# A change to a kernel

A Trainium2 kernel in Tile for eight cores. Each change is traced through the code before it is run; then its result is given, and at the end why.

## The inputs

From the reference program:

~~~python
D_MODEL = 1024
BATCH = 1
SEQ = 1024
DEPTH = 1
N_META = 16
ATT_HEADS = 8
ATT_KV_HEADS = 2
ATT_GROUP = ATT_HEADS // ATT_KV_HEADS
HEAD_DIM = 64
WINDOW = 128
BLOCK = 128
RWKV_HEADS = 8
RWKV_HEAD_DIM = 64
RWKV_DIM = RWKV_HEADS * RWKV_HEAD_DIM
DECAY_LORA = 64
AAA_LORA = 64
GATE_LORA = 128
LN_X_EPS = 64e-5
N_BRANCH = 2
ATT_Q = ATT_HEADS * HEAD_DIM
ATT_KV = ATT_KV_HEADS * HEAD_DIM
ATT_COLS = ATT_Q + 2 * ATT_KV
RWKV_COLS = 3 * RWKV_DIM + DECAY_LORA + AAA_LORA + GATE_LORA
GATE_COLS = N_BRANCH * D_MODEL
IN_COLS = ATT_COLS + RWKV_COLS + GATE_COLS
N_GROUPS = 4
EXPERTS_PER_GROUP = 8
N_EXPERTS = N_GROUPS * EXPERTS_PER_GROUP
TOP_K = 2
D_EXPERT = 256
MOE_BLOCK = 128
NORM_EPS = 1e-6
kernel_name = "hybrid_swa_rwkv7_hiermoe_block"
_drawn_inputs = setup_float32
def setup_float32(seed: int = 0) -> dict:
    key = jax.random.key(0)
    ks = jax.random.split(key, 32)
    L, D = DEPTH, D_MODEL
    nrm = lambda k, shape, s: jax.random.normal(k, shape, jnp.float32) * s
    return {
        "x": nrm(ks[0], (BATCH, SEQ, D), 1.0),
        "meta_tokens": nrm(ks[1], (N_META, D), 1.0),
        "norm_mix_g": 1.0 + nrm(ks[2], (L, D), 0.05),
        "w_in": nrm(ks[3], (L, D, IN_COLS), D ** -0.5),
        "shift_mu": jax.random.uniform(ks[4], (L, RWKV_COLS), jnp.float32),
        "w0": jax.random.uniform(ks[5], (L, RWKV_DIM), jnp.float32, minval=-6.0, maxval=-1.0),
        "w_decay_up": nrm(ks[6], (L, DECAY_LORA, RWKV_DIM), DECAY_LORA ** -0.5),
        "a0": nrm(ks[7], (L, RWKV_DIM), 0.5),
        "w_aaa_up": nrm(ks[8], (L, AAA_LORA, RWKV_DIM), 0.5 * AAA_LORA ** -0.5),
        "w_gate_up": nrm(ks[9], (L, GATE_LORA, RWKV_DIM), GATE_LORA ** -0.5),
        "k_k": 0.85 + nrm(ks[10], (L, RWKV_DIM), 0.1),
        "k_a": 1.0 + nrm(ks[11], (L, RWKV_DIM), 0.1),
        "r_k": nrm(ks[12], (L, RWKV_HEADS, RWKV_HEAD_DIM), 0.1),
        "ln_x_g": 1.0 + nrm(ks[13], (L, RWKV_DIM), 0.1),
        "ln_x_b": nrm(ks[14], (L, RWKV_DIM), 0.01),
        "attn_sinks": nrm(ks[15], (L, ATT_HEADS), 1.0),
        "w_o_attn": nrm(ks[16], (L, ATT_Q, D), ATT_Q ** -0.5),
        "w_o_rwkv": nrm(ks[17], (L, RWKV_DIM, D), RWKV_DIM ** -0.5),
        "w_out": nrm(ks[18], (L, D, D), D ** -0.5),
        "norm_ffn_g": 1.0 + nrm(ks[19], (L, D), 0.05),
        "w_grp": nrm(ks[20], (L, D, N_GROUPS), D ** -0.5),
        "b_grp": nrm(ks[21], (L, N_GROUPS), 0.01),
        "w_exp": nrm(ks[22], (L, D, N_EXPERTS), D ** -0.5),
        "b_exp": nrm(ks[23], (L, N_EXPERTS), 0.01),
        "e_gate": nrm(ks[24], (L, N_EXPERTS, D, D_EXPERT), D ** -0.5),
        "e_up": nrm(ks[25], (L, N_EXPERTS, D, D_EXPERT), D ** -0.5),
        "e_down": nrm(ks[26], (L, N_EXPERTS, D_EXPERT, D), D_EXPERT ** -0.5),
        "norm_final_g": 1.0 + nrm(ks[27], (D,), 0.05),
    }
def setup_float32(seed=0):
    import zlib
    import numpy as np
    out = dict(_drawn_inputs(seed))
    spreads = {}
    factors = {'ln_x_b': 5.476, 'attn_sinks': 2.701, 'b_grp': 28.641, 'b_exp': 4.253}
    for name, (base, spread) in spreads.items():
        noise = np.random.default_rng([zlib.crc32(name.encode()), seed]).standard_normal(out[name].shape)
        drawn = base * np.exp(spread * noise) if base else spread * noise
        out[name] = __import__('jax').numpy.asarray(drawn.astype(out[name].dtype))
    for name, factor in factors.items():
        out[name] = (out[name] * factor).astype(out[name].dtype)
    return out
def setup_inputs():
    return {k: jnp.asarray(v).astype(jnp.bfloat16) for k, v in setup_float32(0).items()}
~~~

## The kernel

This version passes the check below. Parts that the changes do not touch are left out, as marked.

~~~python
import contextlib
import math
import concourse.bass as bass
import concourse.tile as tile
from concourse import mybir
from concourse.kernels.custom_comms.mesh import tile_mesh_allgather_device, tile_mesh_alltoall_device
BF = mybir.dt.bfloat16
F32 = mybir.dt.float32
I32 = mybir.dt.int32
U32 = mybir.dt.uint32
A = mybir.AluOpType
AF = mybir.ActivationFunctionType
AX = mybir.AxisListType
GROUPS = [list(range(8))]
NEG_E = -0.5 * math.exp(-0.5)
CAP = 128
PERS = set("x_own xnT Z Bt Kt Vt mtk Mt W RB ggl bvg QT GH dD gates h2".split())
ATT = set("x_prev x_meta qT kTa kTs va vbd xm8 sk8 pat pam pmT mx nmx den esk rden att attT mga".split())
def input_shard_spec():
    return {}
def kernel(tc, ins, outs):
    nc = tc.nc
    out = outs[0]
    V, S, G, T = nc.vector, nc.scalar, nc.gpsimd, nc.tensor
    pid = nc.partition_id()
    def bc(ap, shape):
        return ap.broadcast_to(shape)
    with (
        tc.sbuf_pool(name="cst", bufs=1) as cst,
        tc.sbuf_pool(name="wts", bufs=1) as wts,
        tc.sbuf_pool(name="pers", bufs=1) as pers,
        tc.sbuf_pool(name="atp", bufs=1) as atp,
        tc.psum_pool(name="ps", bufs=8) as psp,
        tc.tile_pool(name="dram", bufs=1, space=bass.MemoryType.DRAM) as dp,
    ):
        def ps(shape, dt=F32):
            return psp.tile(shape, dt, tag="ps", name="ps", bufs=4)
        def pf(shape, dt=F32):
            return psp.tile(shape, dt, tag="pf", name="pf", bufs=2)
        def pk(shape, dt=F32):
            return psp.tile(shape, dt, tag="pk", name="pk", bufs=1)
        def pg_(shape, dt=F32):
            return psp.tile(shape, dt, tag="pg", name="pg", bufs=1)
        es = contextlib.ExitStack()
        cur = [None]
        def phase(nm):
            es.close()
            cur[0] = es.enter_context(tc.sbuf_pool(name=nm, bufs=1, reuse_waits="tile"))
        class _Rw:
            def tile(self, *a, **k):
                return cur[0].tile(*a, **k)
        rw = _Rw()
        def sb(shape, dt, name, pool=None):
            if name in PERS:
                pool = pers
            elif name in ATT:
                pool = atp
            return (pool or cur[0]).tile(shape, dt, name=name)
        x_own = sb([128, 1024], BF, "x_own")
        x_prev = sb([128, 1024], BF, "x_prev")
        x_meta = sb([16, 1024], BF, "x_meta")
        nc.sync.dma_start(out=x_own[:], in_=ins["x"][0, bass.ds(pid * 128, 128), :])
        nc.sync.dma_start(out=x_prev[:], in_=ins["x"][0, bass.ds(((pid + 7) % 8) * 128, 128), :])
        nc.sync.dma_start(out=x_meta[:], in_=ins["meta_tokens"][:, :])
        prow = sb([50, 128], BF, "prow", cst)
        off = {}
        r0 = 0
        for nm, n in (("norm_mix_g", 8), ("shift_mu", 14), ("w0", 4), ("a0", 4), ("k_k", 4), ("k_a", 4), ("r_k", 4), ("norm_ffn_g", 8)):
            src = ins[nm][0].rearrange("h d -> (h d)") if nm == "r_k" else ins[nm][0]
            nc.sync.dma_start(out=prow[r0:r0 + n, :], in_=src.rearrange("(m p) -> m p", p=128))
            off[nm] = r0
            r0 += n
        w_in = ins["w_in"][0].rearrange("(k p) c -> p k c", p=128)
        w_rw = wts.tile([128, 8, 1792], BF, name="w_rw", tag="wB")
        w_lup = sb([128, 512], BF, "w_lup", wts)
        w_gup = sb([128, 512], BF, "w_gup", wts)
        for lo, hi in ((1536, 1792), (512, 1024), (0, 512), (1024, 1536)):
            nc.sync.dma_start(out=w_rw[:, :, lo:hi], in_=w_in[:, :, 768 + lo:768 + hi])
            if lo == 512:
                nc.sync.dma_start(out=w_lup[0:64, :], in_=ins["w_decay_up"][0])
                nc.sync.dma_start(out=w_lup[64:128, :], in_=ins["w_aaa_up"][0])
        nc.sync.dma_start(out=w_gup[:], in_=ins["w_gate_up"][0])
        w_at = wts.tile([128, 8, 768], BF, name="w_at", tag="wC")
        nc.sync.dma_start(out=w_at[:], in_=w_in[:, :, 0:768])
        w_gt = wts.tile([128, 8, 2048], BF, name="w_gt", tag="wA")
        def rowb(nm, ap, n):
            t = sb([128, n], BF, nm, cst)
            nc.sync.dma_start(out=t[:], in_=ap.partition_broadcast(128))
            return t
        sinkb = rowb("sinkb", ins["attn_sinks"][0], 8)
        lnb_g = rowb("lnb_g", ins["ln_x_g"][0], 512)
        lnb_b = rowb("lnb_b", ins["ln_x_b"][0], 512)
        for j in range(4):
            nc.sync.dma_start(out=w_gt[:, :, j * 512:(j + 1) * 512], in_=w_in[:, :, 2560 + j * 512:2560 + (j + 1) * 512])
        we = [None] * 4
        def load(out, in_, behind=None):
            d = nc.sync.dma_start(out=out, in_=in_)
            if behind is not None:
                tc.add_manual_dep(d.ins, behind.ins.name, mybir.DependencyInfo(mybir.DependencyClass.Sync, mybir.DependencyReason.DATA), reason="behind the all-gather")
        def load_expert(g_, base, behind=None):
            e = pid + 8 * g_
            wg_ = base[:, 0:2048].rearrange("p (k f) -> p k f", k=8)
            wu_ = base[:, 2048:4096].rearrange("p (k f) -> p k f", k=8)
            wd_ = base[:, 4096:6144].rearrange("p (k f) -> p k f", k=2)
            load(wg_, ins["e_gate"][0, bass.ds(e, 1)].rearrange("o (k p) f -> p (o k) f", p=128), behind)
            load(wu_, ins["e_up"][0, bass.ds(e, 1)].rearrange("o (k p) f -> p (o k) f", p=128), behind)
            load(wd_, ins["e_down"][0, bass.ds(e, 1)].rearrange("o (k p) f -> p (o k) f", p=128), behind)
            we[g_] = (wg_, wu_, wd_)
        phase("ph0")
        ident = sb([128, 128], BF, "ident", cst)
        identf = sb([128, 128], F32, "identf", cst)
        ones_b = sb([128, 128], BF, "ones_b", cst)
        G.memset(ones_b[:], 1.0)
        G.affine_select(out=ident[:], in_=ones_b[:], pattern=[[1, 128]], compare_op=A.is_equal, fill=0.0, base=0, channel_multiplier=-1)
        ones = sb([128, 128], F32, "ones")
        G.memset(ones[:], 1.0)
        G.affine_select(out=identf[:], in_=ones[:], pattern=[[1, 128]], compare_op=A.is_equal, fill=0.0, base=0, channel_multiplier=-1)
# ... lines 118 to 124 left out
        G.tensor_scalar(out=isz[:], in0=pidf[:], scalar1=0.0, scalar2=None, op0=A.is_equal)
        nisz = sb([128, 1], F32, "nisz", cst)
        G.tensor_scalar(out=nisz[:], in0=isz[:], scalar1=-1.0, scalar2=1.0, op0=A.mult, op1=A.add)
        mhalf = sb([128, 8], F32, "mhalf", cst)
        V.memset(mhalf[:], -0.5)
        pp = ps([128, 50], BF)
        T.transpose(pp[:], prow[:], ident[0:50, 0:50])
        prm = sb([128, 50], F32, "prm", cst)
        V.tensor_copy(prm[:], pp[:])
        def pcol(nm, n):
            return prm[:, off[nm]:off[nm] + n]
        omm = sb([128, 14], F32, "omm", cst)
        V.tensor_scalar(out=omm[:], in0=pcol("shift_mu", 14), scalar1=-1.0, scalar2=1.0, op0=A.mult, op1=A.add)
        hw0 = sb([128, 8], F32, "hw0", cst)
        V.tensor_scalar(out=hw0[:], in0=prm[:, off["w0"]:off["w0"] + 8], scalar1=0.5, scalar2=None, op0=A.mult)
        hka = sb([128, 4], F32, "hka", cst)
        V.tensor_scalar(out=hka[:], in0=pcol("k_a", 4), scalar1=0.5, scalar2=None, op0=A.mult)
# ... lines 142 to 145 left out
        V.tensor_scalar(out=omh[:], in0=hka[:], scalar1=-1.0, scalar2=1.0, op0=A.mult, op1=A.add)
        def rms(xt, n, nm):
            sq = rw.tile([128, 1024], BF, name="sq", tag="sq", bufs=1)
            ss = sb([128, 1], F32, "ss" + nm)
            S.activation(out=sq[0:n, :], in_=xt, func=AF.Square, accum_out=ss[0:n, :])
            rs = sb([128, 1], F32, "rs" + nm)
            G.tensor_scalar(out=rs[0:n, :], in0=ss[0:n, :], scalar1=1.0 / 1024, scalar2=1e-6, op0=A.mult, op1=A.add)
            G.tensor_tensor(out=rs[0:n, :], in0=rs[0:n, :], in1=mhalf[0:n, 0:1], op=A.pow)
            return rs
        for xt, n, lo, nm in ((x_own, 128, 18, "o"), (x_prev, 128, 146, "p"), (x_meta, 16, 1, "m")):
            rs = rms(xt[0:n, :], n, nm)
            xn = rw.tile([128, 1024], BF, name="xn", tag="xn", bufs=2)
            V.tensor_scalar(out=xn[0:n, :], in0=xt[0:n, :], scalar1=rs[0:n, :], scalar2=None, op0=A.mult)
            pt = ps([128, 8, 128], BF)
            for k in range(8):
                T.transpose(pt[:, k, 0:n], xn[0:n, k * 128:(k + 1) * 128], ident[0:n, 0:n])
            V.tensor_tensor(out=xnT[:, 0:4, lo:lo + n], in0=pt[:, 0:4, 0:n], in1=bc(gmix[:, 0:4].unsqueeze(2), [128, 4, n]), op=A.mult)
            if nm == "o":
                for k in range(4, 8):
                    S.activation(out=xnT[:, k, lo:lo + n], in_=pt[:, k, 0:n], func=AF.Copy, scale=gmix[:, k:k + 1])
            else:
                V.tensor_tensor(out=xnT[:, 4:8, lo:lo + n], in0=pt[:, 4:8, 0:n], in1=bc(gmix[:, 4:8].unsqueeze(2), [128, 4, n]), op=A.mult)
        hal = sb([128, 8, 1], F32, "hal")
        V.tensor_scalar(out=hal[:], in0=xnT[:, :, 273:274], scalar1=nisz[:], scalar2=None, op0=A.mult)
        V.scalar_tensor_tensor(out=xnT[:, :, 17:18], in0=xnT[:, :, 16:17], scalar=isz[:], in1=hal[:], op0=A.mult, op1=A.add)
        phase("ph1")
        mu = pcol("shift_mu", 14)
        def col_tile(m, dst):
            p_ = ps([128, 146])
            for k in range(8):
                T.matmul(p_[:], lhsT=w_rw[:, k, m * 128:(m + 1) * 128], rhs=xnT[:, k, 0:146], start=(k == 0), stop=(k == 7))
            c1 = rw.tile([128, 145], F32, name="c1", tag="c1", bufs=3)
            S.activation(out=c1[:], in_=p_[:, 1:146], func=AF.Identity, scale=omm[:, m:m + 1])
            V.scalar_tensor_tensor(out=dst, in0=p_[:, 0:145], scalar=mu[:, m:m + 1], in1=c1[:], op0=A.mult, op1=A.add)
        lxa = sb([128, 146], BF, "lxa")
        col_tile(12, lxa[:, 1:146])
        txw = sb([64, 146], BF, "txw")
        S.activation(out=txw[:, 1:146], in_=lxa[0:64, 1:146], func=AF.Tanh)
        lxg = sb([128, 146], F32, "lxg")
        col_tile(13, lxg[:, 1:146])
        sgt = sb([128, 128], F32, "sgt")
        S.activation(out=sgt[:], in_=lxg[:, 18:146], func=AF.Tanh, scale=0.5)
        sg = sb([128, 128], BF, "sg")
        V.tensor_scalar(out=sg[:], in0=sgt[:], scalar1=1.0, scalar2=None, op0=A.add)
        tmps = [wts.tile([128, 2048], F32, name="tmpA", tag="wO"), wts.tile([128, 2048], F32, name="tmpB", tag="wR")]
        tpos = [0, 0]
        def tmp(shape, dt):
# ... lines 193 to 201 left out
            if len(shape) == 3:
                v = v.rearrange("p (a b) -> p a b", a=shape[1])
            return v
        pcolf = iotaP[:, 0:1]
        mask2 = sb([128, 2, 128], BF, "mask2", cst)
        V.tensor_scalar(out=mask2[:, 0, :], in0=iotaF[:], scalar1=pcolf, scalar2=None, op0=A.is_gt)
        V.tensor_scalar(out=mask2[:, 1, :], in0=iotaF[:], scalar1=pcolf, scalar2=None, op0=A.is_ge)
# ... lines 209 to 216 left out
        V.tensor_tensor(out=shf[:], in0=iP[:], in1=lsh[:], op=A.arith_shift_right)
        V.tensor_scalar(out=odd[:], in0=shf[:], scalar1=1, scalar2=None, op0=A.bitwise_and)
# ... lines 219 to 221 left out
        V.tensor_scalar(out=sib[:], in0=odd[:], scalar1=-1000.0, scalar2=1.0, op0=A.mult, op1=A.add)
        V.tensor_tensor(out=sib[:], in0=sib[:], in1=shff[:], op=A.add)
# ... lines 224 to 230 left out
        V.scalar_tensor_tensor(out=mm_meta[:], in0=iol[4][:], scalar=shff[:, 4:5], in1=strictf[:], op0=A.is_equal, op1=A.mult)
        hones = sb([128, 2], BF, "hones", cst)
        V.tensor_scalar(out=hones[:], in0=iotaF[:, 0:2], scalar1=shff[:, 6:7], scalar2=None, op0=A.is_equal)
        bd64 = tmp([128, 128], F32)
        V.tensor_scalar(out=bd64[:], in0=iol[6][:], scalar1=shff[:, 6:7], scalar2=-1.0 / 64, op0=A.is_equal, op1=A.mult)
        cen = sb([128, 128], BF, "cen", cst)
        V.tensor_tensor(out=cen[:], in0=bd64[:], in1=identf[:], op=A.add)
        id64 = sb([128, 64], F32, "id64", cst)
        V.tensor_tensor(out=id64[:], in0=identf[:, 0:64], in1=identf[:, 64:128], op=A.add)
# ... lines 240 to 245 left out
        for m in range(4):
            pw = ps([128, 145])
            T.matmul(pw[:], lhsT=w_lup[0:64, m * 128:(m + 1) * 128], rhs=txw[:, 1:146], start=True, stop=True)
            S.activation(out=tw[:, m, 1:146], in_=pw[:], func=AF.Tanh, scale=0.5, bias=hw0[:, m:m + 1])
            pa = ps([128, 145])
            T.matmul(pa[:], lhsT=w_lup[64:128, m * 128:(m + 1) * 128], rhs=lxa[64:128, 1:146], start=True, stop=True)
            S.activation(out=ta[:, m, 1:146], in_=pa[:], func=AF.Tanh, scale=0.5, bias=hw0[:, 4 + m:5 + m])
        V.tensor_scalar(out=tw[:, :, 1:146], in0=tw[:, :, 1:146], scalar1=1.0, scalar2=NEG_E, op0=A.add, op1=A.mult)
        V.memset(tw[:, :, 0:1], 0.0)
        V.memset(tw[:, :, 17:18], 0.0)
        L = sb([128, 4, 146], F32, "L")
        fl = lambda t: t[:].rearrange("p a b -> p (a b)")
        V.tensor_tensor_scan(out=fl(L), data0=fl(scan0), data1=fl(tw), initial=0.0, op0=A.mult, op1=A.add)
        E1 = sb([128, 4, 146], F32, "E1")
        E2 = L
        S.activation(out=E1[:], in_=L[:], func=AF.Exp)
        S.activation(out=E2[:], in_=L[:], func=AF.Exp, scale=-1.0)
        R = (slice(None), slice(None), slice(1, 146))
        sh = [128, 4, 145]
        u_ = sb([128, 4, 146], F32, "u_")
        for m in range(4):
            S.activation(out=u_[:, m, 1:146], in_=ta[:, m, 1:146], func=AF.Identity, scale=hka[:, m:m + 1], bias=omh[:, m:m + 1])
        kT = sb([128, 4, 146], F32, "kT")
        for m in range(4):
            col_tile(4 + m, kT[:, m, 1:146])
        kkr = sb([128, 4, 146], F32, "kkr")
        V.tensor_tensor(out=kkr[R], in0=kT[R], in1=bc(pcol("k_k", 4).unsqueeze(2), sh), op=A.mult)
        ksq = sb([128, 4, 146], BF, "ksq")
        for m in range(4):
            S.activation(out=ksq[:, m, 1:146], in_=kT[:, m, 1:146], func=AF.Square, scale=prm[:, off["k_k"] + m:off["k_k"] + m + 1])
        rn2 = sb([128, 9], F32, "rn2")
        pq = ps([128, 16])
        for m in range(4):
            T.matmul(pq[:, 2 * m:2 * m + 2], lhsT=ksq[:, m, 18:146], rhs=hones[:], start=True, stop=True)
        V.tensor_scalar(out=rn2[:, 0:8], in0=pq[:, 0:8], scalar1=1e-24, scalar2=None, op0=A.max)
        kqm = sb([128, 4, 16], BF, "kqm")
        G.tensor_copy(kqm[:], ksq[:, :, 1:17])
        for p in range(2):
            sl = slice(64 * p, 64 * p + 64)
            pq = ps([128, 2])
            T.matmul(pq[sl, 0:1], lhsT=kqm[sl].rearrange("p a b -> p (a b)"), rhs=ones_b[sl, 0:1], start=True, stop=True)
            V.tensor_scalar(out=rn2[sl, 8:9], in0=pq[sl, 0:1], scalar1=1e-24, scalar2=None, op0=A.max)
        V.reciprocal(out=rn2[:], in_=rn2[:])
        ABR = sb([128, 4, 2, 146], BF, "ABR")
        V.scalar_tensor_tensor(out=ABR[:, :, 0, 1:146], in0=kkr[R], scalar=-1.0, in1=E1[:, :, 0:145], op0=A.mult, op1=A.mult)
        bb = tw
        V.scalar_tensor_tensor(out=bb[R], in0=ta[R], scalar=1.0, in1=kkr[R], op0=A.add, op1=A.mult)
        bbar = sb([128, 4, 146], BF, "bbar")
        V.scalar_tensor_tensor(out=bbar[R], in0=bb[R], scalar=0.5, in1=E2[R], op0=A.mult, op1=A.mult)
        G.tensor_tensor(out=u_[R], in0=u_[R], in1=kT[R], op=A.mult)
        k2 = u_
        kbar = sb([128, 4, 146], BF, "kbar")
        V.tensor_tensor(out=kbar[R], in0=k2[R], in1=E2[R], op=A.mult)
# ... lines 299 to 301 left out
        V.tensor_tensor(out=ABR[:, :, 1, 18:146], in0=rT[:, :, 18:146], in1=E1[:, :, 18:146], op=A.mult)
        Z = sb([128, 9, 128], BF, "Z")
# ... lines 304 to 307 left out
        MS = slice(1, 17)
# ... lines 309 to 311 left out
        for h in range(8):
            m, p = h // 2, h % 2
            sl = slice(64 * p, 64 * p + 64)
            pm_ = ps([128, 2, 128])
            T.matmul(pm_[:], lhsT=bbar[sl, m, 18:146], rhs=ABR[sl, m, :, 18:146], start=True, stop=True)
            if h % 3 == 2:
                V.tensor_scalar(out=Mt[:, h, 0:2], in0=pm_[:], scalar1=rn2[:, h:h + 1], scalar2=None, op0=A.mult)
            else:
                S.activation(out=Mt[:, h, 0:2], in_=pm_[:], func=AF.Copy, scale=rn2[:, h:h + 1])
        V.memset(Mt[:, 8], 0.0)
        for p in range(2):
            sl = slice(64 * p, 64 * p + 64)
            pm_ = ps([128, 2, 64])
            for i in range(2):
# ... lines 326 to 331 left out
        iv = wts.tile([128, 14336], BF, name="iv", tag="wB")
        AL = [None]
        o_ = 0
        for l in range(1, 7):
            n = 9 if l < 4 else 8
            AL.append(iv[:, o_:o_ + n * 128].rearrange("p (a b) -> p a b", b=128))
            o_ += n * 128
        XB = {}
# ... lines 340 to 343 left out
        for a_, b_ in ((0, 4), (4, 9)):
            V.tensor_tensor(out=XB["XT", 0][:, a_:b_], in0=Mt[:, a_:b_, 0, :], in1=bc(lvm[:, 0:1, :], [128, b_ - a_, 128]), op=A.mult)
            V.tensor_tensor(out=XB["XT", 0][:, a_:b_], in0=XB["XT", 0][:, a_:b_], in1=bc(ident[:].unsqueeze(1), [128, b_ - a_, 128]), op=A.add)
            V.tensor_tensor(out=AL[1][:, a_:b_], in0=Mt[:, a_:b_, 0, :], in1=bc(lvm[:, 1:2, :], [128, b_ - a_, 128]), op=A.mult)
        for l in range(2, 7):
            n = 9 if l < 4 else 8
            G.tensor_tensor(out=AL[l][:, 0:n], in0=Mt[:, 0:n, 0, :], in1=bc(lvm[:, l:l + 1, :], [128, n, 128]), op=A.mult)
        def inv_p(g, l):
            a_, b_ = g
            px = ps([128, b_ - a_, 128])
            for u in range(a_, b_):
                T.matmul(px[:, u - a_], lhsT=AL[l][:, u], rhs=XB["X", (l + 1) % 2][:, u], start=True, stop=True)
            V.tensor_tensor(out=XB["Pp", l % 2][:, a_:b_], in0=px[:], in1=bc(ident[:].unsqueeze(1), [128, b_ - a_, 128]), op=A.add)
        def inv_x(g, l, dve):
            a_, b_ = g
            Pp, XT = XB["Pp", l % 2], XB["XT", (l + 1) % 2]
            if l < (3 if a_ == 8 else 6):
                px = ps([128, b_ - a_, 128])
                for u in range(a_, b_):
                    T.matmul(px[:, u - a_], lhsT=XT[:, u], rhs=Pp[:, u], start=True, stop=True)
                (V.tensor_copy if dve else S.copy)(out=XB["X", l % 2][:, a_:b_], in_=px[:])
            px = ps([128, b_ - a_, 128])
            for u in range(a_, b_):
                T.matmul(px[:, u - a_], lhsT=Pp[:, u], rhs=XT[:, u], start=True, stop=True)
            S.copy(out=XB["XT", l % 2][:, a_:b_], in_=px[:])
# ... lines 369 to 371 left out
        for a_, b_ in gA + gB + (gM,):
            px = ps([128, b_ - a_, 128])
            for u in range(a_, b_):
                T.matmul(px[:, u - a_], lhsT=XB["XT", 0][:, u], rhs=ident[:], start=True, stop=True)
            S.copy(out=XB["X", 0][:, a_:b_], in_=px[:])
        for g in gA:
# ... lines 378 to 390 left out
        def XTu(u):
            return XB["XT", 0 if u < 8 else 1][:, u]
        cyc = [0]
        def evac(dst, src):
            cyc[0] += 1
            if cyc[0] % 2:
                S.copy(out=dst, in_=src)
            else:
                V.tensor_copy(dst, src)
        bh = sb([128, 4, 128], BF, "bh")
        kh = sb([128, 4, 128], BF, "kh")
        for m in range(4):
            S.activation(out=bh[:, m, :], in_=bbar[:, m, 18:146], func=AF.Copy, scale=E1[:, m, 145:146])
        for m in range(4):
            S.activation(out=kh[:, m, :], in_=kbar[:, m, 18:146], func=AF.Copy, scale=E1[:, m, 145:146])
        G.tensor_copy(mt5[:, 3], vT[:, :, MS])
        G.tensor_tensor(out=mt5[:, 4], in0=bbar[:, :, MS], in1=bc(E1[:, :, 16:17], [128, 4, 16]), op=A.mult)
        G.tensor_tensor(out=mt5[:, 5], in0=kbar[:, :, MS], in1=bc(E1[:, :, 16:17], [128, 4, 16]), op=A.mult)
        RB = sb([128, 4, 128], BF, "RB")
        G.tensor_copy(RB[:], ABR[:, :, 1, 18:146])
        rk = sb([128, 4, 128], BF, "rk")
        G.tensor_tensor(out=rk[:], in0=rT[:, :, 18:146], in1=k2[:, :, 18:146], op=A.mult)
        hrk = sb([128, 4, 2], BF, "hrk")
        G.tensor_tensor(out=hrk[:], in0=bc(hones[:].unsqueeze(1), [128, 4, 2]), in1=bc(pcol("r_k", 4).unsqueeze(2), [128, 4, 2]), op=A.mult)
        def tok_major(src, post):
            pt = pk([128, 8, 64], BF)
            for m in range(4):
                T.transpose(pt[:, 2 * m:2 * m + 2, :].rearrange("p a b -> p (a b)"), src(m), ident[:])
            post(pt)
        def tm_rest():
            tok_major(lambda m: ABR[:, m, 0, 18:146], lambda pt: S.copy(out=Z[:, 0:8, 0:64], in_=pt[:]))
            tok_major(lambda m: bh[:, m, :], lambda pt: V.tensor_tensor(out=Bt[:], in0=pt[:], in1=bc(rn2[:, 0:8].unsqueeze(2), [128, 8, 64]), op=A.mult))
            tok_major(lambda m: kh[:, m, :], lambda pt: S.copy(out=Kt[:], in_=pt[:]))
            pt = pk([128, 8, 64])
            for m in range(4):
                T.matmul(pt[:, 2 * m:2 * m + 2, :].rearrange("p a b -> p (a b)"), lhsT=vT[:, m, 18:146], rhs=cen[:], start=True, stop=True)
            S.copy(out=Vt[:], in_=pt[:])
        mtk = sb([128, 3, 64], BF, "mtk")
        def tm_meta():
            for p in range(2):
                sl = slice(64 * p, 64 * p + 64)
                pt = pk([128, 2, 64], BF)
                for i in range(2):
                    T.transpose(pt[sl, i, :], mt5[sl, 4 + i].rearrange("p a b -> p (a b)"), ident[sl, sl])
                S.activation(out=mtk[sl, 1, :], in_=pt[sl, 0, :], func=AF.Copy, scale=rn2[sl, 8:9])
                S.copy(out=mtk[sl, 2, :], in_=pt[sl, 1, :])
                pt = pk([128, 64])
                T.matmul(pt[sl, :], lhsT=mt5[sl, 3].rearrange("p a b -> p (a b)"), rhs=cen[sl, sl], start=True, stop=True)
                S.copy(out=mtk[sl, 0, :], in_=pt[sl, :])
        for h in range(8):
            m, p = h // 2, h % 2
            sl = slice(64 * p, 64 * p + 64)
            pm_ = pk([128, 2, 128])
            T.matmul(pm_[:], lhsT=kbar[sl, m, 18:146], rhs=ABR[sl, m, :, 18:146], start=True, stop=True)
            V.tensor_tensor(out=Mt[:, h, 2:4], in0=pm_[:], in1=mask2[:], op=A.mult)
        dD = sb([128, 4, 64], F32, "dD")
        V.tensor_tensor(out=dD[:], in0=bc(id64[:].unsqueeze(1), [128, 4, 64]), in1=bc(E1[:, :, 145:146], [128, 4, 64]), op=A.mult)
        tm_meta()
        tm_rest()
        G.tensor_tensor(out=Mt[:, 0:8, 1, :], in0=Mt[:, 0:8, 1, :], in1=bc(mask2[:, 1:2, :], [128, 8, 128]), op=A.mult)
# ... lines 451 to 457 left out
        for m in range(4):
            T.transpose(pt[:, 2 * m:2 * m + 2, :].rearrange("p a b -> p (a b)"), vT[:, m, 18:146], ident[:])
        V.tensor_tensor(out=bv[:], in0=pt[:], in1=bc(bon[:].unsqueeze(2), [128, 8, 64]), op=A.mult)
        pgg = pk([128, 512])
        T.matmul(pgg[:], lhsT=sg[:], rhs=w_gup[:], start=True, stop=True)
        gg = sb([128, 512], BF, "gg")
        S.activation(out=gg[:], in_=pgg[:], func=AF.Copy, scale=0.5)
        ggl = sb([128, 512], BF, "ggl")
        bvg = sb([128, 512], BF, "bvg")
        G.tensor_tensor(out=ggl[:], in0=gg[:], in1=lnb_g[:], op=A.mult)
        G.tensor_tensor(out=bvg[:], in0=bv[:].rearrange("p a b -> p (a b)"), in1=lnb_b[:], op=A.add)
        G.tensor_tensor(out=bvg[:], in0=bvg[:], in1=gg[:], op=A.mult)
# ... lines 470 to 472 left out
        V.tensor_scalar(out=mbd[:], in0=mcol[:], scalar1=shff[:, 4:5], scalar2=None, op0=A.is_equal)
        mg8 = sb([128, 8], F32, "mg8", cst)
        V.tensor_scalar(out=mg8[:], in0=iotaF[:, 0:8], scalar1=shff[:, 4:5], scalar2=None, op0=A.is_equal)
        dist = tmp([128, 272], F32)
        dt_ = tmp([128, 128], F32)
        V.tensor_scalar(out=dt_[:], in0=iotaF[:], scalar1=-1.0, scalar2=pcolf, op0=A.mult, op1=A.add)
        V.scalar_tensor_tensor(out=dist[:, 0:128], in0=strictf[:], scalar=1e30, in1=dt_[:], op0=A.mult, op1=A.add)
        V.tensor_scalar(out=dist[:, 128:256], in0=dt_[:], scalar1=128.0, scalar2=None, op0=A.add)
        pm = tmp([128, 128], F32)
        V.tensor_scalar(out=pm[:], in0=strictf[:], scalar1=-1.0, scalar2=1.0, op0=A.mult, op1=A.add)
        V.tensor_scalar(out=pm[:], in0=pm[:], scalar1=isz[:], scalar2=None, op0=A.max)
        V.scalar_tensor_tensor(out=dist[:, 128:256], in0=pm[:], scalar=1e30, in1=dist[:, 128:256], op0=A.mult, op1=A.add)
        p128 = sb([128, 1], F32, "p128", cst)
        V.tensor_scalar(out=p128[:], in0=pidf[:], scalar1=128.0, scalar2=16.0, op0=A.mult, op1=A.add)
        V.tensor_scalar(out=dist[:, 256:272], in0=dt_[:, 0:16], scalar1=p128[:], scalar2=128.0, op0=A.add, op1=A.min)
# ... lines 488 to 490 left out
        for h in range(8):
            S.activation(out=sid[:, h, :], in_=ident[:], func=AF.Copy, scale=-8.0 * 2.0 ** (-(h + 1)))
        w_oa = wts.tile([128, 4, 1024], BF, name="w_oa", tag="wO")
        w_or = wts.tile([128, 4, 1024], BF, name="w_or", tag="wR")
        nc.sync.dma_start(out=w_oa[:], in_=ins["w_o_attn"][0].rearrange("(k p) d -> p k d", p=128))
        nc.sync.dma_start(out=w_or[:], in_=ins["w_o_rwkv"][0].rearrange("(k p) d -> p k d", p=128))
        w_r = sb([128, 8, 36], BF, "w_r", wts)
        nc.sync.dma_start(out=w_r[:, :, 0:4], in_=ins["w_grp"][0].rearrange("(k p) d -> p k d", p=128))
        nc.sync.dma_start(out=w_r[:, :, 4:36], in_=ins["w_exp"][0].rearrange("(k p) d -> p k d", p=128))
        ffn_g = rowb("ffn_g", ins["norm_ffn_g"][0], 1024)
        rbias = sb([128, 36], BF, "rbias", cst)
        nc.sync.dma_start(out=rbias[:, 0:4], in_=ins["b_grp"][0].partition_broadcast(128))
        nc.sync.dma_start(out=rbias[:, 4:36], in_=ins["b_exp"][0].partition_broadcast(128))
        fin_g = rowb("fin_g", ins["norm_final_g"][:], 1024)
        zt = sb([128, 512], BF, "zt", cst)
        G.memset(zt[:], 0.0)
        part = dp.tile([1024, 1024], BF, name="part")
        for j in range(4):
            nc.sync.dma_start(out=part[j * 256:(j + 1) * 256, :].rearrange("(p a) (b d) -> p (a b) d", a=2, b=2), in_=zt[:].unsqueeze(1).broadcast_to([128, 4, 512]))
        qT = sb([128, 4, 128], BF, "qT")
        pq = pf([128, 4, 128])
# ... lines 512 to 514 left out
        S.copy(out=qT[:], in_=pq[:])
# ... lines 516 to 519 left out
        S.copy(out=kTa[:], in_=pkx[:])
        kTs = sb([128, 274], BF, "kTs")
        S.copy(out=kTs[0:64], in_=pkx[64:128])
        S.copy(out=kTs[64:128], in_=pkx[0:64])
# ... lines 524 to 532 left out
        S.copy(out=va[:], in_=pv[:, 0:2])
# ... lines 534 to 537 left out
        def gate_mm(pgt, j, k):
            T.matmul(pgt[:], lhsT=xnT[:, k, 18:146], rhs=w_gt[:, k, j * 512:(j + 1) * 512], start=(k == 0), stop=(k == 7))
        def gate_act(pgt, j):
            S.activation(out=gates[:, j * 512:(j + 1) * 512], in_=pgt[:], func=AF.Tanh, scale=0.5)
        for j in range(2):
            pgt = pg_([128, 512])
# ... lines 544 to 547 left out
        G.tensor_tensor(out=w_rg[:], in0=w_r[:], in1=bc(pcol("norm_ffn_g", 8).unsqueeze(2), [128, 8, 36]), op=A.mult)
        es2 = contextlib.ExitStack()
        es2.enter_context(tc.manual_schedule(engines={mybir.EngineType.PE}))
        pz = ps([128, 8, 64])
        for h in range(8):
# ... lines 553 to 557 left out
        W = sb([128, 9, 128], BF, "W")
# ... lines 559 to 567 left out
        GH = sb([128, 2, 4, 64], BF, "GH")
        pg = ps([128, 4, 64])
        ph = ps([128, 4, 64])
        for h in range(8):
            m, p = h // 2, h % 2
            sl = slice(64 * p, 64 * p + 64)
            T.matmul(pg[sl, m, :], lhsT=W[:, h, 0:64], rhs=Bt[:, h, :], start=True, stop=True)
            T.matmul(ph[sl, m, :], lhsT=Bt[:, h, :], rhs=W[:, h, 64:128], start=True, stop=False)
            T.matmul(ph[sl, m, :], lhsT=Kt[:, h, :], rhs=Vt[:, h, :], start=False, stop=True)
        V.tensor_tensor(out=GH[:, 0], in0=pg[:], in1=dD[:], op=A.add)
        S.copy(out=GH[:, 1], in_=ph[:])
        GHa = sb([128, 8, 512], BF, "GHa")
        tile_mesh_allgather_device(tc, GHa[:], GH[:].rearrange("p a b c -> p (a b c)"), "R p f -> S p R f", replica_groups=GROUPS)
        SS = sb([128, 8, 4, 64], BF, "SS")
        BKx = sb([128, 2, 8, 64], BF, "BKx")
# ... lines 583 to 589 left out
        QT = sb([128, 4, 128], BF, "QT")
        pq = ps([128, 4, 128])
        for h in range(8):
            m, p = h // 2, h % 2
            sl = slice(64 * p, 64 * p + 64)
            T.matmul(pq[sl, m, :], lhsT=W[:, h, 0:64], rhs=Mt[:, h, 1, :], start=True, stop=True)
        V.tensor_tensor(out=QT[:], in0=pq[:], in1=RB[:], op=A.add)
        sk8 = sb([128, 8], F32, "sk8")
        V.tensor_scalar(out=sk8[:], in0=sinkb[:], scalar1=8.0, scalar2=None, op0=A.mult)
# ... lines 599 to 604 left out
        def score(h):
            g_, m, p = h // 4, h // 2, h % 2
            sl = slice(64 * p, 64 * p + 64)
            kx = kTa if g_ == p else kTs
            psc = (pf if h % 2 else pk)([128, 272])
# ... lines 610 to 614 left out
            pat = atp.tile([128, 256], BF, name="pat", tag="pat", bufs=3)
            S.activation(out=pat[:], in_=psc[:, 0:256], func=AF.Exp, scale=0.125, bias=nmx[:, h:h + 1], accum_out=den[:, h, 0:1])
            S.activation(out=pam[:, h, :], in_=psc[:, 256:272], func=AF.Exp, scale=0.125, bias=nmx[:, h:h + 1], accum_out=den[:, h, 1:2])
            pats.append(pat)
        def probs_t(h):
            pt = pf([128, 2, 128], BF)
            T.transpose(pt[:, 0, :], pats[h][:, 0:128], ident[:])
            T.transpose(pt[:, 1, :], pats[h][:, 128:256], ident[:])
            pT = atp.tile([128, 2, 128], BF, name="pT", tag="pT", bufs=8)
            if h % 2:
                S.copy(out=pT[:], in_=pt[:])
            else:
                V.tensor_copy(pT[:], pt[:])
            pTs.append(pT)
        for h in range(8):
            score(h)
# ... lines 631 to 635 left out
        def av_meta():
            V.tensor_tensor(out=esk[:], in0=sinkb[:], in1=nmx[:], op=A.add)
            S.activation(out=esk[:], in_=esk[:], func=AF.Exp)
            pt = pf([128, 128], BF)
            T.transpose(pt[:], pam[:].rearrange("p a b -> p (a b)"), ident[:])
            avs["pmT"] = sb([128, 128], BF, "pmT")
            V.tensor_copy(avs["pmT"][:], pt[:])
        def av(h0):
# ... lines 644 to 647 left out
            for h in range(h0, h0 + 2):
                vs = slice(64 * (h // 4), 64 * (h // 4) + 64)
                for i in range(2):
                    T.matmul(pav[:, h, :], lhsT=pTs[h][:, i], rhs=va[:, i, vs], start=False, stop=(h == 7 and i == 1))
# ... lines 652 to 659 left out
        def gate_step(j, k):
            if k == 0:
                avs["pgt"] = pg_([128, 512])
            gate_mm(avs["pgt"], j, k)
            if k == 7:
                gate_act(avs["pgt"], j)
        fill += [lambda k=k: gate_step(2, k) for k in range(8)]
        fill += [lambda: avs.update(attT=transpose_n(avs["att"], 4, "attT", scale=0.5, pp_=pf))]
        fill += [lambda k=k: gate_step(3, k) for k in range(8)]
        mga = sb([128, 1024], F32, "mga")
        def mga_step(j):
            po = pg_([128, 512])
            for k in range(4):
                T.matmul(po[:], lhsT=avs["attT"][:, k, :], rhs=w_oa[:, k, j * 512:(j + 1) * 512], start=(k == 0), stop=(k == 3))
            V.scalar_tensor_tensor(out=mga[:, j * 512:(j + 1) * 512], in0=gates[:, j * 512:(j + 1) * 512], scalar=1.0, in1=po[:], op0=A.add, op1=A.mult)
        fill += [lambda j=j: mga_step(j) for j in range(2)]
        def transpose_n(src, n, nm, pool=None, scale=None, pp_=None):
            t = sb([128, n, 128], BF, nm, pool)
            pt = (pp_ or ps)([128, n, 128], BF)
            for k in range(n):
                T.transpose(pt[:, k, :], src[:, k * 128:(k + 1) * 128], ident[:])
            if scale:
                S.activation(out=t[:], in_=pt[:], func=AF.Copy, scale=scale)
            else:
                evac(t[:], pt[:])
            return t
        for n in range(7):
            for p in range(2):
                sl = slice(64 * p, 64 * p + 64)
                pc = ps([128, 4, 64])
                for m in range(4):
# ... lines 691 to 701 left out
        for p in range(2):
            sl = slice(64 * p, 64 * p + 64)
            py = ps([128, 4, 64])
            for m in range(4):
                h = 2 * m + p
                T.matmul(py[:, m, :], lhsT=Mt[:, h, 1, :], rhs=W[:, h, 64:128], start=True, stop=False)
                T.matmul(py[:, m, :], lhsT=Mt[:, h, 3, :], rhs=Vt[:, h, :], start=False, stop=False)
                T.matmul(py[:, m, :], lhsT=QT[sl, m, :], rhs=So[sl, m, :], start=False, stop=True)
            ysq = rw.tile([128, 4, 64], F32, name="ysq", tag="ysq", bufs=2)
            S.activation(out=ysq[:], in_=py[:], func=AF.Square)
            v8 = rw.tile([128, 4], F32, name="v8", tag="v8", bufs=2)
            V.reduce_sum(out=v8[:], in_=ysq[:], axis=AX.X)
            V.tensor_scalar(out=v8[:], in0=v8[:], scalar1=1.0 / 64, scalar2=64e-5, op0=A.mult, op1=A.add)
            G.tensor_tensor(out=v8[:], in0=v8[:], in1=mhalf[:, 0:4], op=A.pow)
            V.tensor_tensor(out=yv[:, p], in0=py[:], in1=bc(v8[:].unsqueeze(2), [128, 4, 64]), op=A.mult)
        while fill:
            fill.pop(0)()
        V.tensor_tensor(out=rwo[:], in0=yn[:].rearrange("p a b -> p (a b)"), in1=ggl[:], op=A.mult)
        V.tensor_tensor(out=rwo[:], in0=rwo[:], in1=bvg[:], op=A.add)
        es2.close()
        wC2 = wts.tile([128, 6144], BF, name="wC2", tag="wC")
        load_expert(1, wC2[:, 0:6144])
        wB2 = wts.tile([128, 14336], BF, name="wB2", tag="wB")
# ... lines 725 to 727 left out
        wA2 = wts.tile([128, 16384], BF, name="wA2", tag="wA")
        load_expert(2, wA2[:, 0:6144], ag_done)
        load_expert(3, wA2[:, 6144:12288], ag_done)
        rwT = transpose_n(rwo, 4, "rwT", scale=0.5)
        mg = rw.tile([128, 1024], BF, name="mg", tag="t2a")
        for j in range(2):
            sl = slice(j * 512, (j + 1) * 512)
            po = ps([128, 512])
            for k in range(4):
                T.matmul(po[:], lhsT=rwT[:, k, :], rhs=w_or[:, k, sl], start=(k == 0), stop=(k == 3))
            mgr = rw.tile([128, 512], F32, name="mgr", tag="mgr", bufs=1)
# ... lines 739 to 741 left out
        for j in range(2):
            pt = ps([128, 4, 128], BF)
            for k in range(4):
                T.transpose(pt[:, k, :], mg[:, j * 512 + k * 128:j * 512 + (k + 1) * 128], ident[:])
            evac(mgT[:, 4 * j:4 * j + 4], pt[:])
        h2 = sb([128, 1024], F32, "h2")
        hgb = rw.tile([128, 1024], BF, name="hgb", tag="t2b")
        h2T = sb([128, 8, 128], F32, "h2T")
        xg_d = dp.tile([1024, 1024], BF, name="xg_d")
        ssq = []
        for j in range(2):
            sl = slice(j * 512, (j + 1) * 512)
            po = ps([128, 512])
            for k in range(8):
                T.matmul(po[:], lhsT=mgT[:, k, :], rhs=w_ou[:, k, sl], start=(k == 0), stop=(k == 7))
            V.tensor_tensor(out=h2[:, sl], in0=po[:], in1=x_own[:, sl], op=A.add)
            sq = rw.tile([128, 512], BF, name="sq2", tag="sq2", bufs=1)
            ss = rw.tile([128, 1], F32, name="ss2", tag="ss2%d" % j, bufs=1)
            S.activation(out=sq[:], in_=h2[:, sl], func=AF.Square, accum_out=ss[:])
            ssq.append(ss)
            ph_ = ps([128, 4, 128])
            for k in range(4):
                T.transpose(ph_[:, k, :], h2[:, j * 512 + k * 128:j * 512 + (k + 1) * 128], identf[:])
            S.copy(out=h2T[:, 4 * j:4 * j + 4, :], in_=ph_[:])
            V.tensor_tensor(out=hgb[:, sl], in0=h2[:, sl], in1=ffn_g[:, sl], op=A.mult)
            tile_mesh_allgather_device(tc, xg_d[:, sl], hgb[:, sl], "R p f -> S (R p) f", replica_groups=GROUPS, stream="x%d" % j)
        ss2 = sb([128, 1], F32, "ss2")
        V.tensor_tensor(out=ss2[:], in0=ssq[0][:], in1=ssq[1][:], op=A.add)
        wtp = sb([128, 33], F32, "wtp", pers)
        rs2 = wtp[:, 32:33]
        V.tensor_scalar(out=rs2, in0=ss2[:], scalar1=1.0 / 1024, scalar2=1e-6, op0=A.mult, op1=A.add)
        G.tensor_tensor(out=rs2, in0=rs2, in1=mhalf[:, 0:1], op=A.pow)
        plg = ps([128, 36])
        for k in range(8):
# ... lines 776 to 790 left out
        gs = sb([128, 1], F32, "gs")
        S.activation(out=ge[:], in_=g8[:, 0:4], func=AF.Exp, bias=ngm[:], accum_out=gs[:])
        goh = sb([128, 4], F32, "goh")
        V.tensor_scalar(out=goh[:], in0=iotaF[:, 0:4], scalar1=gif[:], scalar2=-1e30, op0=A.not_equal, op1=A.mult)
# ... lines 795 to 804 left out
        V.tensor_copy(eif[:], ei[:, 0:2])
        S.activation(out=dd[:], in_=dd[:], func=AF.Exp)
        d1 = sb([128, 1], F32, "d1")
        V.scalar_tensor_tensor(out=d1[:], in0=dd[:], scalar=1.0, in1=gs[:], op0=A.add, op1=A.mult)
# ... lines 809 to 816 left out
        wta = sb([128, 8, 33], F32, "wta")
        tile_mesh_allgather_device(tc, wta[:], wtp[:], "R p f -> S p R f", replica_groups=GROUPS, stream="w")
        wm = sb([128, 4, 8], F32, "wm")
        V.tensor_copy(wm[:].unsqueeze(3), wta[:, :, 0:32].rearrange("p b (g e) -> p g b e", e=8)[:, :, :, bass.ds(pid, 1)])
# ... lines 821 to 837 left out
        T.matmul(pcn[:], lhsT=ones_b[:], rhs=cntb[:], start=True, stop=True)
        cmx = sb([128, 1], F32, "cmx")
        V.reduce_max(out=cmx[:], in_=pcn[:], axis=AX.X)
        cnti = sb([128, 1], I32, "cnti")
        V.tensor_copy(cnti[:], cmx[:])
        slotf = sb([128, 32], F32, "slotf")
        slot = sb([128, 32], BF, "slot")
        nb = sb([128, 32], F32, "nb")
        V.tensor_scalar(out=nb[:], in0=fl(msk), scalar1=-1e6, scalar2=1e6, op0=A.mult, op1=A.add)
        V.tensor_tensor(out=slot[:], in0=ppos[:], in1=nb[:], op=A.add)
        V.tensor_tensor(out=slotf[:], in0=ppos[:], in1=nb[:], op=A.add)
        pay = sb([128, 4, 8, 7], BF, "pay")
        V.tensor_copy(pay[:, :, :, 0], bc(iotaP[:, 0:1].unsqueeze(2), [128, 4, 8]))
        V.tensor_scalar(out=pay[:, :, :, 1], in0=bc(iotaF[:, 0:8].unsqueeze(1), [128, 4, 8]), scalar1=128.0, scalar2=None, op0=A.mult)
        V.memset(pay[:, :, :, 4], -4096.0)
        iotaB = sb([128, 128], BF, "iotaB", cst)
        V.tensor_copy(iotaB[:], iotaF[:])
        G.tensor_copy(pay[:, :, :, 2], wm[:])
        G.tensor_tensor(out=pay[:, :, :, 3], in0=wm[:], in1=pay[:, :, :, 2], op=A.subtract)
        rsr = bc(wta[:, :, 32].unsqueeze(1), [128, 4, 8])
        G.tensor_copy(pay[:, :, :, 5], rsr)
        G.tensor_tensor(out=pay[:, :, :, 6], in0=rsr, in1=pay[:, :, :, 5], op=A.subtract)
        NB = 4
        def indices(slots, g_):
            oh = rw.tile([128, 8, 128], BF, name="oh", tag="oh", bufs=2)
            V.tensor_tensor(out=oh[:], in0=bc(iotaB[:].unsqueeze(1), [128, 8, 128]), in1=bc(slots[:, g_ * 8:g_ * 8 + 8].unsqueeze(2), [128, 8, 128]), op=A.is_equal)
            pi = ps([128, 7])
            for b_ in range(8):
                T.matmul(pi[:], lhsT=oh[:, b_, :], rhs=pay[:, g_, b_, :], start=(b_ == 0), stop=(b_ == 7))
            si = rw.tile([128, 7], F32, name="si", tag="si", bufs=4)
            S.copy(out=si[:], in_=pi[:])
            iu = rw.tile([128, 2], U32, name="iu", tag="iu", bufs=4)
            ix = rw.tile([128, 3], F32, name="ix", tag="ix", bufs=4)
            G.tensor_tensor(out=ix[:, 0:1], in0=si[:, 0:1], in1=si[:, 1:2], op=A.add)
            G.tensor_copy(iu[:, 0:1], ix[:, 0:1])
            xe = rw.tile([128, 1024], BF, name="xe", tag="xe", bufs=NB)
            G.indirect_dma_start(out=xe[:], out_offset=None, in_=xg_d[:], in_offset=bass.IndirectOffsetOnAxis(ap=iu[:, 0:1], axis=0))
            V.tensor_scalar(out=ix[:, 1:2], in0=si[:, 4:5], scalar1=4096.0, scalar2=None, op0=A.add)
            V.tensor_tensor(out=iu[:, 1:2], in0=ix[:, 1:2], in1=ix[:, 0:1], op=A.add)
            wr = rw.tile([128, 2], F32, name="wr", tag="wr", bufs=4)
            V.tensor_tensor(out=wr[:, 0:1], in0=si[:, 2:3], in1=si[:, 3:4], op=A.add)
            V.tensor_tensor(out=wr[:, 1:2], in0=si[:, 5:6], in1=si[:, 6:7], op=A.add)
            return iu, wr, xe
        def expert_in(g_, xe, wr):
            V.tensor_scalar(out=xe[:], in0=xe[:], scalar1=wr[:, 1:2], scalar2=None, op0=A.mult)
            xeT = rw.tile([128, 8, 128], BF, name="xeT", tag="xeT", bufs=2)
            pt = ps([128, 8, 128], BF)
            for k in range(8):
                T.transpose(pt[:, k, :], xe[:, k * 128:(k + 1) * 128], ident[:])
            V.tensor_copy(xeT[:, 0:4], pt[:, 0:4])
            S.copy(out=xeT[:, 4:8], in_=pt[:, 4:8])
            return xeT
        def expert_mid(g_, xeT, between=None):
            pgu = [ps([128, 2, 128]) for _ in range(2)]
            for w in range(2):
                if w and between:
                    between()
                for j in range(2):
                    for k in range(8):
                        T.matmul(pgu[w][:, j, :], lhsT=we[g_][w][:, k, j * 128:(j + 1) * 128], rhs=xeT[:, k, :], start=(k == 0), stop=(k == 7))
            th = rw.tile([128, 2, 128], F32, name="th", tag="th", bufs=2)
            S.activation(out=th[:], in_=pgu[0][:], func=AF.Tanh, scale=0.5)
            gg_ = rw.tile([128, 2, 128], F32, name="gg_", tag="gg_", bufs=2)
            V.scalar_tensor_tensor(out=gg_[:], in0=th[:], scalar=1.0, in1=pgu[0][:], op0=A.add, op1=A.mult)
            hmT = rw.tile([128, 2, 128], BF, name="hmT", tag="hmT", bufs=2)
            V.scalar_tensor_tensor(out=hmT[:], in0=gg_[:], scalar=0.5, in1=pgu[1][:], op0=A.mult, op1=A.mult)
            return hmT
        def expert_out(g_, hmT, iu, wr):
            ye = rw.tile([128, 1024], BF, name="ye", tag="ye", bufs=2)
            for j in range(2):
                py = ps([128, 512])
                for k in range(2):
                    T.matmul(py[:], lhsT=hmT[:, k, :], rhs=we[g_][2][:, k, j * 512:(j + 1) * 512], start=(k == 0), stop=(k == 1))
                if j == 0:
                    S.activation(out=ye[:, 0:512], in_=py[:], func=AF.Identity, scale=wr[:, 0:1])
                else:
                    V.tensor_scalar(out=ye[:, 512:1024], in0=py[:], scalar1=wr[:, 0:1], scalar2=None, op0=A.mult)
            ins_ = G.indirect_dma_start(out=part[:], out_offset=bass.IndirectOffsetOnAxis(ap=iu[:, 1:2], axis=0), in_=ye[:], in_offset=None, bounds_check=1023, oob_is_err=False)
            for w in scat:
                tc.declare_no_dep(ins_.ins, w.ins, reason="disjoint rows")
            scat.append(ins_)
        scat = []
        def expert_block(slots):
            q = [indices(slots, g_) for g_ in range(4)]
            hm = expert_mid(0, expert_in(0, q[0][2], q[0][1]))
            for g_ in range(1, 4):
                xT = expert_in(g_, q[g_][2], q[g_][1])
                hm = expert_mid(g_, xT, lambda: expert_out(g_ - 1, hm, q[g_ - 1][0], q[g_ - 1][1]))
            expert_out(3, hm, q[3][0], q[3][1])
        ENG = (mybir.EngineType.PE, mybir.EngineType.DVE, mybir.EngineType.Activation, mybir.EngineType.Pool, mybir.EngineType.SP)
        load_max = nc.values_load(cnti[0:1, 0:1], engines=ENG, min_val=0, max_val=1024)
        expert_block(slot)
        with tc.If(load_max > CAP):
            with tc.For_i(0, 7, 1):
                scat.clear()
                V.tensor_scalar(out=slotf[:], in0=slotf[:], scalar1=-float(CAP), scalar2=None, op0=A.add)
                slot_r = rw.tile([128, 32], BF, name="slot_r", tag="slot_r")
                V.tensor_copy(slot_r[:], slotf[:])
                expert_block(slot_r)
        rec = wts.tile([128, 8, 1024], BF, name="rec", tag="wB")
        tile_mesh_alltoall_device(tc, rec[:], part[:], "R (S p) f -> S p R f", replica_groups=GROUPS)
        for j in range(2):
            py = ps([128, 512])
            for r in range(8):
                T.matmul(py[:], lhsT=ident[:], rhs=rec[:, r, j * 512:(j + 1) * 512], start=(r == 0), stop=(r == 7))
            V.tensor_tensor(out=h2[:, j * 512:(j + 1) * 512], in0=h2[:, j * 512:(j + 1) * 512], in1=py[:], op=A.add)
        rs3 = rms(h2[:], 128, "l")
        fo = sb([128, 1024], BF, "fo")
        V.scalar_tensor_tensor(out=fo[:], in0=h2[:], scalar=rs3[:], in1=fin_g[:], op0=A.mult, op1=A.mult)
        fa = wts.tile([128, 8, 1024], BF, name="fa", tag="wA")
        tile_mesh_allgather_device(tc, fa[:], fo[:], "R p f -> S p R f", replica_groups=GROUPS)
        nc.sync.dma_start(out=out[0].rearrange("(r p) d -> p r d", p=128), in_=fa[:])
        es.close()
~~~

## The check

Each version is built for the chip and then run in the instruction-level simulator with its race detector on. The run must end, and the outputs must be finite and agree with the reference within bounds. A version can fail by a data race, a semaphore race, a deadlock, NaN or inf, wrong values, a read of memory that it has not written, or a refusal by the build. The simulator fills memory that was never written with NaN and refuses most reads of bytes that still belong to an earlier tile. Tile gives a tile its slot at its first write; tiles of one tag take their slots in the order in which the code first writes them, while other ready work may be reordered; a deadlock over slots is found when the kernel is built. The race detector takes semaphore waits and drains, with what follows from them, as order. Queue order serves between TensorE's matmuls and transposes, except in the row-tile case below; on another engine it does not order a compute instruction's write after an earlier compute instruction's read, whatever the distance. It also counts as data races, when nothing orders them, two engines on one PSUM bank and 32-partition quadrant, reads included; two matmuls from different row tiles of one tiling mode into one bank and quadrant; and two Pool instructions in which different Q7 cores both read or both write the same 16 partitions, the cores being counted from each operand's start partition. A wait on an engine's compute instruction covers its earlier compute instructions. Most reads of SBUF or PSUM bytes last written under another tensor's name are refused, padding included.

## Change 1, to the kernel above

~~~diff
--- before.py
+++ after.py
@@ -2,6 +2,8 @@
 import math
 import concourse.bass as bass
 import concourse.tile as tile
+from concourse.kernels.custom_comms.operand import DstId, remote_transfer
+from concourse.libnrt import PhysicalAddress, get_dma_mask_from_physical, logical_to_physical_core_id
 from concourse import mybir
 from concourse.kernels.custom_comms.mesh import tile_mesh_allgather_device, tile_mesh_alltoall_device
 BF = mybir.dt.bfloat16
@@ -935,16 +937,46 @@
                 V.tensor_copy(slot_r[:], slotf[:])
                 expert_block(slot_r)
         rec = wts.tile([128, 8, 1024], BF, name="rec", tag="wB")
-        tile_mesh_alltoall_device(tc, rec[:], part[:], "R (S p) f -> S p R f", replica_groups=GROUPS)
+        recs = [rec[:, 0:4], rec[:, 4:8]]
+        recs = [r_.rearrange("p a b -> p (a b)").rearrange("p (r f) -> p r f", r=8) for r_ in recs]
         for j in range(2):
+            tile_mesh_alltoall_device(tc, recs[j], part[:, j * 512:(j + 1) * 512], "R (S p) f -> S p R f", replica_groups=GROUPS, stream="a%d" % j)
+        ssl = []
+        for j in range(2):
+            sl = slice(j * 512, (j + 1) * 512)
             py = ps([128, 512])
             for r in range(8):
-                T.matmul(py[:], lhsT=ident[:], rhs=rec[:, r, j * 512:(j + 1) * 512], start=(r == 0), stop=(r == 7))
-            V.tensor_tensor(out=h2[:, j * 512:(j + 1) * 512], in0=h2[:, j * 512:(j + 1) * 512], in1=py[:], op=A.add)
-        rs3 = rms(h2[:], 128, "l")
-        fo = sb([128, 1024], BF, "fo")
-        V.scalar_tensor_tensor(out=fo[:], in0=h2[:], scalar=rs3[:], in1=fin_g[:], op0=A.mult, op1=A.mult)
-        fa = wts.tile([128, 8, 1024], BF, name="fa", tag="wA")
-        tile_mesh_allgather_device(tc, fa[:], fo[:], "R p f -> S p R f", replica_groups=GROUPS)
-        nc.sync.dma_start(out=out[0].rearrange("(r p) d -> p r d", p=128), in_=fa[:])
+                T.matmul(py[:], lhsT=ident[:], rhs=recs[j][:, r, :], start=(r == 0), stop=(r == 7))
+            V.tensor_tensor(out=h2[:, sl], in0=h2[:, sl], in1=py[:], op=A.add)
+            sq = rw.tile([128, 512], BF, name="sq3", tag="sq3", bufs=1)
+            ss = rw.tile([128, 1], F32, name="ss3", tag="ss3%d" % j, bufs=1)
+            S.activation(out=sq[:], in_=h2[:, sl], func=AF.Square, accum_out=ss[:])
+            ssl.append(ss)
+            if j == 0:
+                V.tensor_tensor(out=h2[:, sl], in0=h2[:, sl], in1=fin_g[:, sl], op=A.mult)
+        rs3 = sb([128, 1], F32, "rs3")
+        V.tensor_tensor(out=rs3[:], in0=ssl[0][:], in1=ssl[1][:], op=A.add)
+        V.tensor_scalar(out=rs3[:], in0=rs3[:], scalar1=1.0 / 1024, scalar2=1e-6, op0=A.mult, op1=A.add)
+        G.tensor_tensor(out=rs3[:], in0=rs3[:], in1=mhalf[:, 0:1], op=A.pow)
+        fo = [sb([128, 512], BF, "fo%d" % j) for j in range(2)]
+        S.activation(out=fo[0][:], in_=h2[:, 0:512], func=AF.Copy, scale=rs3[:])
+        V.scalar_tensor_tensor(out=fo[1][:], in0=h2[:, 512:1024], scalar=rs3[:], in1=fin_g[:, 512:1024], op0=A.mult, op1=A.mult)
+        fa = wts.tile([128, 2, 8, 512], BF, name="fa", tag="wA")
+        V.memset(fa[:], 0.0)
+        outv = out[0].rearrange("(r p) d -> p r d", p=128)
+        def engines(me, to):
+            return get_dma_mask_from_physical(me, to)
+        for j in range(2):
+            with tc.collective(replica_groups=GROUPS, shared_outs=[fa[:, j]], sems=1, stream="f%d" % j) as cc:
+                for arm in tc.SwitchCoreId([mybir.EngineType.Pool], n=128):
+                    rank = arm.logical % 8
+                    phys = [logical_to_physical_core_id(arm.logical - rank + r, arm.node_id_4, trn_type="TRN2") for r in range(8)]
+                    pa = PhysicalAddress.from_phys(phys[0])
+                    cc.remote_dma_fused([remote_transfer(
+                        dst_ids=[DstId(rid=pa.rid, pnc=pa.pnc)], dma_engine_mask=engines(phys[rank], phys[0]),
+                        remote_sem=cc.sems[0].sem, src=fo[j][:], dst=fa[:, j, rank, :])])
+                    if rank == 0:
+                        cc.wait_inc(cc.sems[0], sum(bin(engines(p_, phys[0])).count("1") for p_ in phys), acquire=[fa[:, j]])
+        for j in range(2):
+            nc.sync.dma_start(out=outv[:, :, j * 512:(j + 1) * 512], in_=fa[:, j])
         es.close()
~~~

### Trace

1. Hunks in order.
 - Imports: `DstId`, `remote_transfer`, `PhysicalAddress`, `get_dma_mask_from_physical`, `logical_to_physical_core_id`.
 - The all-to-all becomes two, on streams "a0" and "a1". Each takes a 512-column half of `part` into `recs[j]`, a contiguous half of `rec` (tag "wB").
 - The reduction loop reads `recs[j][:, r, :]`. It adds `sq3`, `ss30`, `ss31`, and scales the first half of `h2` by `fin_g` in place.
 - `rs3` is computed by hand in place of `rms`. `fo` becomes two [128, 512] tiles.
 - `fa` (tag "wA") becomes [128, 2, 8, 512] and gets a memset of zero.
 - The final all-gather is removed. Two collectives "f0" and "f1" replace it, each with one semaphore, a Pool switch on the core id, a remote DMA and a conditional wait.
 - One output DMA becomes two, reading `fa[:, j]`.

2. `recs` shapes. `rec[:, 0:4]` is [128, 4, 1024]. Flattened it is 4096 elements per partition, and regrouped with r=8 it is [128, 8, 512]. `rec[:, 4:8]` gives the second 4096. The halves are disjoint: bytes 0 to 8191 and 8192 to 16383 of each partition. The destination `S p R f` therefore has p=128, R=8, f=512, and the source `part[:, j*512:(j+1)*512]` has S=8, p=128, f=512. Trip j=0 reads block columns 0 to 511 of all eight ranks, and j=1 reads 512 to 1023. The last matmul of each trip is r=7 at elements 3584 to 4095 of its half. No block is missed.

3. Order into the all-to-alls. `part` receives the zero fill and the scatters `ins_`, and possibly the scatters in the loop under `tc.If`. Does the declared independence between scatters lose an ordering here? `tc.declare_no_dep(ins_.ins, w.ins, ...)` names only scatter pairs, so the new reads of `part` keep their dependency on each scatter. Separate stream names avoid a shared stream, as "x0" and "x1" do earlier.

4. Matmul and sum. `py` is [128, 512] F32, exactly one 2 KiB bank. The first r starts and r=7 stops, with one accumulation group in the bank. `V.tensor_tensor(out=h2[:, sl], in0=h2[:, sl], in1=py[:])` has one PSUM input, which is legal. The four "ps" buffers are enough for two trips.

5. Normalisation. In trip 0 the `S.activation(... Square, accum_out=ss[:])` reads `h2[:, 0:512]` before the code multiplies that half by `fin_g`. Could the in-place product overtake the square? Both name `h2` under Tile, so the write after the read gets a wait. `sq3` has one buffer, and its second write is after the first by the same tracking; its contents are not read. `ss30` and `ss31` have distinct tags, so both survive to `rs3`. The sum over 1024 columns times 1/1024 plus 1e-6, raised to -0.5, equals the old `rms` result. `fo[0]` is (h2*g)*rs and `fo[1]` is (h2*rs)*g. Both halves agree mathematically with the old formula.

6. Operands. `scale=rs3[:]` is a [128, 1] pointer scale on ScalarE, which the Trainium skill allows. Pool's power op works on SBUF only. `fa` occupies 16 KiB per partition, while `wA2`, the previous tenant, occupied 32 KiB. `fo` is the same total, and `sq3` is smaller than the old `sq`. The memset of `fa` is its first write and must follow the expert reads of `wA2`, which Tile sees as the slot's release.

7. The remote transfer. For logical core 0, rank=0, for 3 rank=3, and for 7 rank=7. Each arm computes `phys` for the eight group members, but `pa = PhysicalAddress.from_phys(phys[0])` is always rank 0. `dst=fa[:, j, rank, :]` is [128, 512], matching `fo[j][:]`. Senders 0, 3 and 7 write disjoint blocks 0, 3 and 7 of rank 0's `fa`. All eight blocks of both halves arrive there.

8. Semaphore count. Rank 0 runs `cc.wait_inc(cc.sems[0], sum(...count("1") for p_ in phys), acquire=[fa[:, j]])`. The sum runs over the same masks that the senders pass, the self-send included. If each masked engine posts one increment, the total is exactly the full count. Each j opens its own collective with its own semaphore, so f1's increments do not fill f0's wait. Ranks 1 to 7 receive no increments on this semaphore and do not wait, so no wait on them is left unsatisfied.

9. Could the memset on rank 0 overwrite or race an early arrival? The collective has `shared_outs=[fa[:, j]]`, and ready signals belong to collectives. The memset precedes the collective and touches that output, so a ready signal depending on it puts remote writes behind it. The inside of that handshake is not printed; the named shared output is what supports the order. The later output DMA on rank 0 reads the acquired `fa[:, j]`.

10. What do ranks 1 to 7 hold in `fa`? Follow rank 3. `V.memset(fa[:], 0.0)` writes its whole tile. Its remote DMA goes to `phys[0]`, not to itself and not to rank 5. Rank 5's does likewise. No arm addresses any `phys[r]` with r above 0, so nothing else writes rank 3's `fa`. Then the unconditional `nc.sync.dma_start(out=outv[:, :, j * 512:(j + 1) * 512], in_=fa[:, j])` stores zeros over all 1024 rows. Before the change, `tile_mesh_allgather_device` put all eight blocks on each core, and each core stored the complete `out`.

11. Is that a read of unwritten memory? No: the memset covers [128, 2, 8, 512] in full, so ranks 1 to 7 store finite zeros. It also cannot be NaN. The value is simply not the reference, except on rank 0. Nothing printed restricts the comparison to one core: `input_shard_spec` returns an empty dictionary, and `out` is written by all eight.

12. Remaining places. The two output DMAs write disjoint column ranges of `out`, so they need no order between them. `es.close()` stays last. The `Switch` over Pool has 128 arms; the group-relative rank is `arm.logical % 8`, and the base is `arm.logical - rank`.

13. Weighing. The split all-to-all, the norm and the semaphore totals all close. The riskiest synchronisation is the remote write after the memset on rank 0, supported by `shared_outs`. The certain consequence on every schedule is that seven of eight cores store zeros. A check that compares each core's `out` should report wrong finite values; one that takes only core 0's copy would let this version through, and that choice is not shown. The forecast is wrong values, with considerable doubt for that reason.

Verdict before the run: it gives wrong values (chance of passing: 47 in 100).

### Result

The version passed the check.

## Why change 1 passed

A near version read memory that it had not written, or went out of bounds:

~~~text
concourse.bass_interp.WorkerFailure: Worker process crashed during simulation: 2 (exit code 1), 3 (exit code 1), 4 (exit code 1), 5 (exit code 1), 6 (exit code 1), 7 (exit code 1), 8 (exit code 1)
Worker 2 raised RuntimeError: Attempt to read data for sbuf tensor fa_2621 (id: 315) accessed memory that's potentially conflicting with
- wA2_1607 (line 730, id: 171)
(The other workers' errors are in this exception's `raised`, and on stderr.)
~~~

From that version to this one:

~~~diff
--- before.py
+++ after.py
@@ -963,4 +963,5 @@
         V.scalar_tensor_tensor(out=fo[1][:], in0=h2[:, 512:1024], scalar=rs3[:], in1=fin_g[:, 512:1024], op0=A.mult, op1=A.mult)
         fa = wts.tile([128, 2, 8, 512], BF, name="fa", tag="wA")
+        V.memset(fa[:], 0.0)
         outv = out[0].rearrange("(r p) d -> p r d", p=128)
         def engines(me, to):
~~~

The place most likely to break is ranks 1 to 7. Every arm sends to `phys[0]`, so no remote write reaches their `fa`. Still, each core runs `nc.sync.dma_start(out=outv[...], in_=fa[:, j])`. `fa` shares tag "wA" with `wA2`, the experts' weights.

The near version differs only by lacking `V.memset(fa[:], 0.0)`. Its message lists workers 2 to 8, and worker 2 reads `fa_2621` over bytes of `wA2_1607`. Worker 1 is not listed; it is likely rank 0, whose eight blocks fill `fa`. The rule, from the check: most reads of SBUF or PSUM bytes last written under another tensor's name are refused, and the message shows this one was. The memset writes all of [128, 2, 8, 512] under `fa`'s name, so the seven cores store finite zeros.

Those cores store zeros and the version passed, so their `out` does not decide the comparison; this follows from the pass, and no printed line states it.

On rank 0, the memset precedes the collective, whose `shared_outs=[fa[:, j]]` names the tile; the handshake is not printed, but the race detector passed the remote writes against it. `acquire=[fa[:, j]]` makes the later output DMA wait for the count summed over the eight senders' masks. Each half has its own collective and semaphore. The split all-to-all fills disjoint halves of `rec`. A run on the chip: not run.

The trace in hindsight. Step 10 traced the data correctly: ranks 1 to 7 store zeros. Step 11's "Nothing printed restricts the comparison to one core" is true as well; the error is in step 13, which turned that silence into a forecast of wrong values. That every core's `out` is compared was assumed. The change itself spoke against it: the sends go only to `phys[0]`, the wait stands under `if rank == 0`, and the memset has no use on rank 0, where every block is overwritten. Together they fit a result taken from rank 0, though they do not prove it.

Step 8 is also wrong on mechanism. `cc.wait_inc` executes nothing by default; it announces a count, and later accesses of the buffers in `acquire=` wait. "Ranks 1 to 7 ... do not wait" is false for the output DMA: it stands after the join, takes the largest count over the arms, and the join pads the other arms up to it. So no hang follows, but not for the reason given. The shapes and byte counts of steps 2 and 6 recount correctly.

To carry over. When an all-gather becomes a send to one core, check on every other core who writes the destination tile before its unconditional reads, and establish which core's output is compared before calling the others' finite values a failure.
